# A change to a kernel

A Trainium2 kernel in Tile for eight cores. Each change is traced through the code before it is run; then its result is given, and at the end why.

## The inputs

From the reference program:

~~~python
D_MODEL = 1024
BATCH = 1
SEQ = 512
DEPTH = 2
N_MIXERS = 3
N_A = len(range(0, DEPTH, N_MIXERS))
N_B = len(range(1, DEPTH, N_MIXERS))
N_C = len(range(2, DEPTH, N_MIXERS))
N_SUBLAYERS = 3
N_MOD = 3
CONV_WIDTH = 31
N_HEADS = 16
HEAD_DIM = D_MODEL // N_HEADS
Q_BLOCK = 128
POOL_WINDOWS = (2, 4, 8, 16)
POOL_GROUPS = len(POOL_WINDOWS)
POOL_GROUP_DIM = D_MODEL // POOL_GROUPS
D_FF = ((8 * D_MODEL // 3 + 127) // 128) * 128
EPS = 1e-6
kernel_name = "hybrid_conv_stickbreak_pool_macaron"
_drawn_inputs = setup_float32
def setup_float32(seed: int = 0) -> dict:
    key = jax.random.key(0)
    ks = jax.random.split(key, 26)
    n = lambda k, shape, s: jax.random.normal(k, shape, jnp.float32) * s
    D, F, G = D_MODEL, D_FF, POOL_GROUP_DIM
    return {
        "x": n(ks[0], (BATCH, SEQ, D), 1.0),
        "c": n(ks[1], (BATCH, D), 1.0),
        "cond_w": n(ks[2], (D, D), D ** -0.5),
        "cond_b": n(ks[3], (D,), 0.02),
        "ada_w": n(ks[4], (DEPTH, D, N_SUBLAYERS * N_MOD * D), 0.1 * D ** -0.5),
        "ada_b": n(ks[5], (DEPTH, N_SUBLAYERS * N_MOD * D), 0.02),
        "norm_g": 1.0 + n(ks[6], (DEPTH, N_SUBLAYERS, D), 0.02),
        "ffn_w1": n(ks[7], (DEPTH, 2, D, F), D ** -0.5),
        "ffn_w3": n(ks[8], (DEPTH, 2, D, F), D ** -0.5),
        "ffn_w2": n(ks[9], (DEPTH, 2, F, D), F ** -0.5),
        "a_w_in": n(ks[10], (N_A, D, 2 * D), D ** -0.5),
        "a_b_in": n(ks[11], (N_A, 2 * D), 0.02),
        "a_dw": n(ks[12], (N_A, CONV_WIDTH, D), CONV_WIDTH ** -0.5),
        "a_dw_b": n(ks[13], (N_A, D), 0.02),
        "a_ln_g": 1.0 + n(ks[14], (N_A, D), 0.02),
        "a_ln_b": n(ks[15], (N_A, D), 0.02),
        "a_w_out": n(ks[16], (N_A, D, D), D ** -0.5),
        "a_b_out": n(ks[17], (N_A, D), 0.02),
        "b_w_qkv": n(ks[18], (N_B, D, 3 * D), D ** -0.5),
        "b_q_g": 1.0 + n(ks[19], (N_B, HEAD_DIM), 0.02),
        "b_k_g": 1.0 + n(ks[20], (N_B, HEAD_DIM), 0.02),
        "b_w_o": n(ks[21], (N_B, D, D), D ** -0.5),
        "p_w": n(ks[22], (N_C, POOL_GROUPS, G, G), G ** -0.5),
        "p_b": n(ks[23], (N_C, POOL_GROUPS, G), 0.02),
        "p_scale": 1.0 + n(ks[24], (N_C, D), 0.1),
    }
def setup_float32(seed=0):
    import zlib
    import numpy as np
    out = dict(_drawn_inputs(seed))
    spreads = {}
    factors = {'cond_b': 8.0,
     'a_b_in': 4.394,
     'a_ln_g': 4.194,
     'a_ln_b': 4.71,
     'a_b_out': 2.816,
     'b_q_g': 8.0,
     'b_k_g': 22.63}
    for name, (base, spread) in spreads.items():
        noise = np.random.default_rng([zlib.crc32(name.encode()), seed]).standard_normal(out[name].shape)
        drawn = base * np.exp(spread * noise) if base else spread * noise
        out[name] = __import__('jax').numpy.asarray(drawn.astype(out[name].dtype))
    for name, factor in factors.items():
        out[name] = (out[name] * factor).astype(out[name].dtype)
    return out
def setup_inputs():
    return {k: jnp.asarray(v).astype(jnp.bfloat16) for k, v in setup_float32(0).items()}
~~~

## The kernel

This version passes the check below.

~~~python
import concourse.bass as bass
import concourse.tile as tile
from concourse import mybir
BF = mybir.dt.bfloat16
F32 = mybir.dt.float32
I32 = mybir.dt.int32
AF = mybir.ActivationFunctionType
OP = mybir.AluOpType
AX8 = ("core_a", "core_b", "hbm")
GROUPS = [list(range(8))]
CHUNKS = [256, 256]
EPS = 1e-6
ET = mybir.EngineType
PSUM = bass.MemoryType.PSUM
def input_shard_spec():
    return {
        "cond_w": (None, AX8),
        "cond_b": (AX8,),
        "ada_w": (None, AX8, None),
        "ffn_w1": (None, None, None, AX8),
        "ffn_w3": (None, None, None, AX8),
        "ffn_w2": (None, None, AX8, None),
        "a_dw": (None, None, AX8),
        "a_dw_b": (None, AX8),
    }
def kernel(tc, ins, outs):
    nc = tc.nc
    out = outs[0]
    V, S, P, T_ = nc.vector, nc.scalar, nc.gpsimd, nc.tensor
    starts = [sum(CHUNKS[:i]) for i in range(len(CHUNKS))]
    NC = len(CHUNKS)
    TK = [n // 8 for n in CHUNKS]
    TO = [sum(TK[:i]) for i in range(NC)]
    SYNC = mybir.DependencyInfo(mybir.DependencyClass.Sync, mybir.DependencyReason.DATA)
    def bcl(ap, n):
        return ap.unsqueeze(len(ap.shape)).broadcast_to(list(ap.shape) + [n])
    def bcm(ap, n):
        return ap.unsqueeze(1).broadcast_to([ap.shape[0], n] + list(ap.shape[1:]))
    with (
        tc.tile_pool(name="wp", bufs=1) as wp,
        tc.tile_pool(name="fw", bufs=1) as fw,
        tc.tile_pool(name="hp", bufs=1) as hp,
        tc.tile_pool(name="rp", bufs=1) as rp,
        tc.tile_pool(name="tp", bufs=2) as tp,
        tc.tile_pool(name="sp", bufs=3) as sp,
        tc.tile_pool(name="adp", bufs=3) as adp,
        tc.tile_pool(name="g1", bufs=2, space=PSUM) as g1,
        tc.tile_pool(name="g2", bufs=4, space=PSUM) as g2,
        tc.tile_pool(name="sm", bufs=2, space=PSUM) as sm,
        tc.manual_schedule(engines={ET.PE, ET.Activation, ET.DVE, ET.SP}),
    ):
        st = {"clock": 0.0, "pe": None}
        def mm(*a, **k):
            i = T_.matmul(*a, **k)
            st["pe"] = i.ins
            st["clock"] += max(26.0, 0.5156 * a[2].free_size()) * 1e-3
            return i
        class Bulk(float):
            hold = False
        class Hold(Bulk):
            hold = True
        def run(threads):
            live = [[g, st["clock"], pr, None, False, True] for g, pr in threads]
            while live:
                pump()
                ok = [t for t in live if (t[3]() if t[3] else t[1] <= st["clock"] + 1e-6)]
                if not ok:
                    st["clock"] = min(t[1] for t in live if not t[3])
                    continue
                t = min(ok, key=lambda t: (t[4], t[5], t[2][0]))
                try:
                    d = next(t[0])
                    t[3] = d if callable(d) else None
                    t[4] = isinstance(d, Bulk)
                    t[5] = not (t[4] and d.hold)
                    t[1] = st["clock"] + (0 if callable(d) else d)
                except StopIteration:
                    live.remove(t)
        queue = []
        wd = []
        def load(dst, src, dep=None):
            i = nc.sync.dma_start(dst, src)
            if dep is not None:
                tc.add_manual_dep(i.ins, dep.name, SYNC, reason="pace")
            elif len(wd) >= 4:
                tc.add_manual_dep(i.ins, wd[-4].name, SYNC, reason="throttle")
            wd.append(i.ins)
        def pump(force=False):
            while queue and (force or queue[0][0] <= st["clock"]):
                _, fn = queue.pop(0)
                fn()
        r0 = wp.tile([9, 128], BF, name="r0")
        nc.scalar.dma_start(r0[0:8, :], ins["c"][0].rearrange("(a b) -> a b", b=128))
        nc.scalar.dma_start(r0[8:9, :], ins["cond_b"][:].unsqueeze(0))
        S.preload_act_table(AF.Silu)
        r3 = wp.tile([31, 128], BF, name="r3")
        nc.scalar.dma_start(r3[:, :], ins["a_dw"][0])
        condw = wp.tile([128, 8, 128], BF, name="condw")
        load(condw[:], ins["cond_w"][:, :].rearrange("(k p) f -> p k f", p=128))
        ada_sb = {}
        for l in range(2):
            for s in range(3):
                ada_sb[l, s] = adp.tile([128, 3072], BF, name=f"ada{l}{s}", tag="ada")
        def load_ada(l, s, a, b, dep=None):
            load(ada_sb[l, s][:, a:b], ins["ada_w"][l, :, s * 3072 + a: s * 3072 + b], dep)
        r1 = wp.tile([48, 128], BF, name="r1")
        rb = wp.tile([72, 2, 128], BF, name="rb")
        xn = tp.tile([128, 4, 1024], BF, name="xn", tag="at2", bufs=1)
        def load_x(i, j, dep=None):
            load(xn[:, i:j, :], ins["x"][0, i * 128:j * 128, :].rearrange("(i p) d -> p i d", p=128), dep)
        load_x(0, 1)
        load_x(1, 2)
        load_ada(0, 0, 0, 2048)
        i_ada = wd[-1]
        nc.sync.dma_start(rb[:], ins["ada_b"][:, :].rearrange("l (j p) -> j l p", p=128))
        nc.sync.dma_start(r1[:, :], ins["norm_g"][:, :, :].rearrange("l s (k p) -> (l s k) p", p=128))
        pid = nc.sync.partition_id()
        zer = wp.tile([128, 256], BF, name="zer")
        ident = wp.tile([128, 128], BF, name="ident")
        ones_m = wp.tile([128, 128], BF, name="ones_m")
        neg1 = wp.tile([128, 128], BF, name="neg1")
        ltri = wp.tile([128, 128], BF, name="ltri")
        one = wp.tile([128, 256], BF, name="one")
        msk = wp.tile([128, 2, 256], BF, name="msk")
        nmsk = wp.tile([128, 2, 256], BF, name="nmsk")
        ub = wp.tile([128, 32 + 512], BF, name="ub")
        P.memset(zer[:], 0.0)
        P.affine_select(ident[:], zer[:, 0:128], [[-1, 128]], OP.not_equal, 1.0, base=0, channel_multiplier=1)
        def more_constants():
            P.memset(ones_m[:], 1.0 / 1024.0)
            P.memset(ub[:, 0:32], 0.0)
            P.memset(neg1[:], -1.0)
            P.affine_select(ltri[:], neg1[:], [[-1, 128]], OP.is_gt, 0.0, base=0, channel_multiplier=1)
            P.memset(one[:], 1.0)
            for i in range(2):
                P.affine_select(msk[:, i, :], one[:], [[1, 256]], OP.is_gt, 0.0, base=-128 * i, channel_multiplier=-1)
                P.affine_select(nmsk[:, i, :], zer[:, 0:256], [[1, 256]], OP.is_gt, -1e30, base=-128 * i, channel_multiplier=-1)
        MS = [(0, 128), (128, 256), (256, 352)]
        wbuf = [(fw.tile([128, 2, 8, 352], BF, name=f"w13_{i}"), fw.tile([128, 3, 1024], BF, name=f"w2_{i}")) for i in range(2)]
        def ffn_pieces(l, s):
            w13, w2 = wbuf[s]
            r = []
            for i, nm in enumerate(("ffn_w1", "ffn_w3")):
                v = ins[nm][l, s].rearrange("(k p) f -> p k f", p=128)
                for a, b, k in [(0, 352, 0), (0, 352, 4)]:
                    e_ = k + 4
                    r.append(lambda dep, i=i, a=a, b=b, k=k, e_=e_, v=v: load(w13[:, i, k:e_, a:b], v[:, k:e_, a:b], dep))
            v = ins["ffn_w2"][l, s]
            r.append(lambda dep: load(w2[:, 0:2, :], v[0:256].rearrange("(m p) d -> p m d", p=128), dep))
            r.append(lambda dep: load(w2[0:96, 2, :], v[256:352], dep))
            return r
        f00 = ffn_pieces(0, 0)
        f00[0](None)
        f00[2](i_ada)
        for fn in (f00[1], f00[3], lambda d: load_x(2, 4, d), lambda d: load_ada(0, 0, 2048, 3072, d), f00[4], f00[5]):
            fn(wd[-2])
        xo = wp.tile([64, 1024], BF, name="xo")
        for c in range(NC):
            v = ins["x"][0, starts[c]:starts[c] + CHUNKS[c], :].rearrange("(r t) d -> r t d", t=TK[c])
            nc.sync.dma_start(xo[TO[c]:TO[c] + TK[c], :], v[bass.ds(pid, 1)].rearrange("r t d -> (r t) d"))
        r2 = wp.tile([29, 128], BF, name="r2")
        def small_loads():
            nc.sync.dma_start(r2[0:8, :], ins["a_ln_g"][0].rearrange("(a b) -> a b", b=128))
            nc.sync.dma_start(r2[8:16, :], ins["a_ln_b"][0].rearrange("(a b) -> a b", b=128))
            nc.sync.dma_start(r2[16:24, :], ins["a_b_out"][0].rearrange("(a b) -> a b", b=128))
            nc.sync.dma_start(r2[24:25, :], ins["a_dw_b"][:, :])
            nc.sync.dma_start(r2[25:27, :], ins["a_b_in"][0].rearrange("(w r p) -> r w p", w=2, r=8)[bass.ds(pid, 1)].rearrange("r w p -> (r w) p"))
            for h in range(2):
                nc.sync.dma_start(r2[27:28, h * 64:(h + 1) * 64], ins["b_q_g"][:, :])
                nc.sync.dma_start(r2[28:29, h * 64:(h + 1) * 64], ins["b_k_g"][:, :])
        win = wp.tile([128, 8, 2, 128], BF, name="win")
        wqkv = wp.tile([128, 8, 3, 128], BF, name="wqkv")
        wout = wp.tile([128, 8, 1024], BF, name="wout", tag="wout")
        wo_t = []
        def dyn(dst, src, nw, w):
            v = src.rearrange("(k p) (w r f) -> p k w r f", p=128, w=nw, r=8)
            nc.sync.dma_start(dst, v[:, :, w, bass.ds(pid, 1), :].rearrange("p k r f -> p k (r f)"))
        def wo_piece(k, dep):
            if not wo_t:
                wo_t.append(wp.tile([128, 8, 1024], BF, name="wo", tag="wout"))
            load(wo_t[0][:, k:k + 2, :], ins["b_w_o"][0, k * 128:(k + 2) * 128, :].rearrange("(k p) d -> p k d", p=128), dep)
        def plan():
            r = []
            def at(ts, fns):
                r.extend(zip(ts, fns))
            def adas(l, s):
                return [lambda a=a: load_ada(l, s, a, a + 1536, st["pe"]) for a in (0, 1536)]
            def ffns(l, s):
                return [lambda f=f: f(st["pe"]) for f in ffn_pieces(l, s)]
            at((1, 2), adas(0, 1))
            at((3,), [small_loads])
            at((5, 6.5), [lambda w=w: dyn(win[:, :, w, :], ins["a_w_in"][0], 2, w) for w in range(2)])
            at((8, 10), adas(0, 2))
            at((12, 14, 16, 18), [lambda k=k: load(wout[:, k:k + 2, :], ins["a_w_out"][0, k * 128:(k + 2) * 128, :].rearrange("(k p) d -> p k d", p=128), st["pe"]) for k in range(0, 8, 2)])
            at((20, 22, 24, 26, 28, 30), ffns(0, 1))
            at((32, 33.5), adas(1, 0))
            at((35, 37, 39, 41, 43, 45), ffns(1, 0))
            at((47, 49), adas(1, 1))
            at((51, 53), adas(1, 2))
            at((55, 57, 59), [lambda w=w: dyn(wqkv[:, :, w, :], ins["b_w_qkv"][0], 3, w) for w in range(3)])
            at((61, 63, 65, 67), [lambda k=k: wo_piece(k, st["pe"]) for k in range(0, 8, 2)])
            at((69, 71, 73, 75, 77, 79), ffns(1, 1))
            return r
        def allgather(dst, src, stream, pat="R p f -> S p R f"):
            with tc.collective(replica_groups=GROUPS, shared_outs=[dst], sems=1, stream=stream) as cc:
                (r,) = cc.sems
                inc = cc.remote_dma_broadcast_einops(dst, src, remote_sem=r, repeat=pat)
                cc.wait_inc(r, inc, acquire=[dst])
        def alltoall(dst, src, stream, pat="R p S f -> S p R f"):
            with tc.collective(replica_groups=GROUPS, shared_outs=[dst], sems=1, stream=stream) as cc:
                (r,) = cc.sems
                inc = cc.remote_dma_broadcast_einops(dst, src, remote_sem=r, rearrange=pat)
                cc.wait_inc(r, inc, acquire=[dst])
        def ex(n):
            return 1.0 + 0.0072 * n
        def transposed(rows, n, name):
            ps = sm.tile([128, 128], BF, name="ps_" + name, tag="sm")
            T_.transpose(ps[:, 0:n], rows, ident[0:n, 0:n])
            t = wp.tile([128, n], F32, name=name)
            (V.tensor_copy if name == "v0" else S.copy)(t[:], ps[:, 0:n])
            return t
        v0 = transposed(r0[:, :], 9, "v0")
        cT = wp.tile([128, 8], BF, name="cT")
        V.tensor_copy(cT[:], v0[:, 0:8])
        vdw = transposed(r3[:, :], 31, "vdw")
        V.tensor_scalar(vdw[:], vdw[:], 0.5, None, OP.mult)
        dg = tp.tile([128, 31, 128], BF, name="dg", tag="of", bufs=1)
        dgj = []
        def tap(n):
            for _ in range(n):
                if len(dgj) < 31:
                    j = len(dgj)
                    dgj.append(j)
                    V.tensor_scalar(dg[:, j, :], ident[:], vdw[:, j:j + 1], None, OP.mult)
        tap(16)
        ps = sm.tile([128, 1], F32, name="ps_e", tag="sm")
        for k in range(8):
            mm(ps[:], condw[:, k, :], cT[:, k:k + 1], start=k == 0, stop=k == 7)
        e = wp.tile([128, 1], BF, name="e")
        S.activation(e[:], ps[:], AF.Silu, bias=v0[:, 8:9])
        MOD = {}
        def ada_mm(cols, name):
            n = len(cols)
            ps = sm.tile([128, n], F32, name="ps_" + name, tag="sm")
            for col, (l, s, j) in enumerate(cols):
                mm(ps[:, col:col + 1], ada_sb[l, s][:, j * 128:(j + 1) * 128], e[:], start=True, stop=True)
            part = wp.tile([128, n], F32, name="pt_" + name)
            S.copy(part[:], ps[:])
            got = wp.tile([128, 8, n], F32, name="gt_" + name)
            allgather(got[:], part[:], "mod")
            return got
        def ada_red(got, l, s, j0, n, name):
            m = wp.tile([128, n], F32, name="md_" + name)
            V.tensor_reduce(m[:], got.rearrange("p r n -> p n r"), mybir.AxisListType.X, OP.add)
            V.tensor_add(m[:], m[:], vb[l][:, s * 24 + j0: s * 24 + j0 + n])
            return m
        def set_ss(l, s, m):
            gs = wp.tile([128, 8], F32, name=f"gs{l}{s}")
            V.scalar_tensor_tensor(gs[:], m[:, 8:16], 1.0, v1[:, (l * 3 + s) * 8:(l * 3 + s) * 8 + 8], OP.add, OP.mult)
            MOD[l, s, "sh"], MOD[l, s, "gs"] = m[:, 0:8], gs
        def set_gate(l, s, m):
            gt = wp.tile([128, 8], F32, name=f"gate{l}{s}")
            f = 1.0 if s == 1 else 0.5
            V.tensor_scalar(gt[:], m, f, f, OP.mult, OP.add)
            MOD[l, s, "gate"] = gt
        def newton(y, v):
            V.tensor_scalar(y.bitcast(I32), v.bitcast(I32), -0.5, 1597463007.0, OP.mult, OP.add)
            t = sp.tile(list(y.shape), F32, name="nt", tag="nt")
            u = sp.tile(list(y.shape), F32, name="nu", tag="nu")
            V.tensor_tensor(t[:], y, y, OP.mult)
            V.tensor_tensor(t[:], t[:], v, OP.mult)
            V.tensor_scalar(u[:], t[:], 0.37507803, -1.25126731, OP.mult, OP.add)
            V.tensor_tensor(u[:], u[:], t[:], OP.mult)
            V.scalar_tensor_tensor(y, u[:], 1.87619001, y, OP.add, OP.mult)
        ssx = wp.tile([128, 4], F32, name="ssx")
        rsx = wp.tile([128, 4], F32, name="rsx")
        xT = tp.tile([128, 4, 8, 128], BF, name="xT", tag="hc", bufs=1)
        def xsq(c):
            for i in range(starts[c] // 128, (starts[c] + CHUNKS[c]) // 128):
                j = tp.tile([128, 1024], BF, name="junk", tag="junk", bufs=1)
                S.activation(j[:], xn[:, i, :], AF.Square, accum_out=ssx[:, i:i + 1])
        def xscale(c):
            a, b = starts[c] // 128, (starts[c] + CHUNKS[c]) // 128
            V.tensor_scalar(ssx[:, a:b], ssx[:, a:b], 1.0 / 1024.0, EPS, OP.mult, OP.add)
            newton(rsx[:, a:b], ssx[:, a:b])
            for i in range(a, b):
                V.tensor_scalar(xn[:, i, :], xn[:, i, :], rsx[:, i:i + 1], None, OP.mult)
        def xtrans(c):
            r = []
            for i in range(starts[c] // 128, (starts[c] + CHUNKS[c]) // 128):
                ps = g2.tile([128, 8, 128], BF, name="ps_x", tag="g2")
                for k in range(8):
                    T_.transpose(ps[:, k, :], xn[:, i, k * 128:(k + 1) * 128], ident[:])
                r.append((i, ps))
            return r
        def xmod(r):
            sh, gs = MOD[0, 0, "sh"], MOD[0, 0, "gs"]
            for k in range(8):
                for i, ps in r:
                    o = xT[:, i, k, :]
                    if i % 2:
                        V.tensor_scalar(o, ps[:, k, :], gs[:, k:k + 1], sh[:, k:k + 1], OP.mult, OP.add)
                    else:
                        S.activation(o, ps[:, k, :], AF.Identity, scale=gs[:, k:k + 1], bias=sh[:, k:k + 1])
        xsq(0)
        g00 = ada_mm([(0, 0, j) for j in range(16)], "m00")
        xscale(0)
        vb = [transposed(rb[:, l, :], 72, f"vb{l}") for l in range(2)]
        v1 = transposed(r1[:, :], 48, "v1")
        xt0 = xtrans(0)
        set_ss(0, 0, ada_red(g00[:], 0, 0, 0, 16, "m00"))
        xmod(xt0)
        def xin(c):
            if c:
                yield 3.2
                xsq(c)
                xscale(c)
                yield 3.0
                r = xtrans(c)
                xmod(r)
                yield 2.0
        def h0(c):
            return lambda k: xT[:, starts[c] // 128:(starts[c] + CHUNKS[c]) // 128, k, :]
        def hk(hb):
            return lambda k: hb[:, :, k, :]
        xr = {}
        flag = set()
        st["clock"] = 0.0
        queue.extend(plan())
        SV = {}
        def at_clock(x):
            return max(0.0, x - st["clock"])
        def own_x():
            more_constants()
            for _ in range(5):
                yield 1.0
                tap(3)
            yield 1.5
            ps = sm.tile([128, 8, 64], BF, name="ps_xo", tag="sm")
            for k in range(8):
                T_.transpose(ps[:, k, :], xo[:, k * 128:(k + 1) * 128], ident[0:64, 0:64])
            for c in range(NC):
                xr[c] = wp.tile([128, 8, TK[c]], F32, name=f"xr{c}")
                S.copy(xr[c][:], ps[:, :, TO[c]:TO[c] + TK[c]])
        def taps():
            yield 8.0
            v2 = transposed(r2[:, :], 29, "v2")
            SV["v2"] = v2
            hbb = wp.tile([128, 1], F32, name="hbb")
            V.tensor_scalar(hbb[:], v2[:, 26:27], 0.5, None, OP.mult)
            SV["hbb"] = hbb
            qg = wp.tile([128, 1], F32, name="qg")
            V.tensor_scalar(qg[:], v2[:, 27:28], 0.125, None, OP.mult)
            SV["qg"] = qg
        def mods():
            yield 4.5
            g = ada_mm([(0, 0, j) for j in range(16, 24)], "m00g")
            yield 2.0
            set_gate(0, 0, ada_red(g[:], 0, 0, 16, 8, "m00g")[:])
            flag.add("gate00")
            for l, s, when in ((0, 1, 8.0), (0, 2, 16.0), (1, 0, 40.0), (1, 1, 54.0), (1, 2, 58.0)):
                yield at_clock(when)
                g = ada_mm([(l, s, j) for j in range(24)], f"m{l}{s}")
                yield 3.0
                m = ada_red(g[:], l, s, 0, 24, f"m{l}{s}")
                set_ss(l, s, m)
                set_gate(l, s, m[:, 16:24])
                if (l, s) == (0, 1):
                    gbo = wp.tile([128, 8], F32, name="gbo")
                    V.tensor_tensor(gbo[:], MOD[0, 1, "gate"][:], SV["v2"][:, 16:24], OP.mult)
                    SV["gbo"] = gbo
                flag.add(("mod", l, s))
        HB = {}
        def ffn(l, s, c, h):
            n, T = CHUNKS[c], TK[c]
            w13, w2 = wbuf[s]
            hid = tp.tile([128, 3, n], BF, name="hid", tag=f"hid{c}", bufs=1)
            for m, (a, b) in enumerate(MS):
                M = b - a
                ps = g1.tile([128, 2, n], F32, name="ps_g1", tag="g1")
                for i in range(2):
                    for k in range(8):
                        mm(ps[0:M, i, :], w13[:, i, k, a:b], h(k), start=k == 0, stop=k == 7)
                    if i == 0:
                        yield Hold(0)
                si = tp.tile([128, n], BF, name="si", tag=f"si{c}")
                S.activation(si[0:M, :], ps[0:M, 0, :], AF.Silu)
                V.tensor_tensor(hid[0:M, m, :], si[0:M, :], ps[0:M, 1, :], OP.mult)
                yield Bulk(0)
            if (l, s) == (0, 0):
                yield lambda: "gate00" in flag
            if (l, s) == (1, 1):
                yield lambda: "zheld" not in flag
            gate = MOD[l, 2 * s, "gate"]
            src = tp.tile([128, 8, 8, T], BF, name="rs_s", tag=f"rs_s{c}", bufs=1)
            cp = 512 // n
            na = 8 // cp
            def part(pt, d0, m):
                M = MS[m][1] - MS[m][0]
                for b in range(cp):
                    d = d0 + b
                    mm(pt[:, b, :], w2[0:M, m, d * 128:(d + 1) * 128], hid[0:M, m, :], start=m == 0 and b == 0, stop=m == 2, skip_group_check=True)
            def evict(pt, d0):
                for b in range(cp):
                    d = d0 + b
                    o = src[:, :, d, :]
                    i_ = pt[:, b, :].rearrange("p (r t) -> p r t", t=T)
                    if (d0 // cp) % 2:
                        V.tensor_scalar(o, i_, gate[:, d:d + 1], None, OP.mult)
                    else:
                        S.activation(o, i_, AF.Copy, scale=gate[:, d:d + 1])
            na2 = 2 if na >= 2 else na
            pts = [g2.tile([128, cp, n], F32, name="ps_g2", tag="g2") for _ in range(na2)]
            for m in range(2):
                for a in range(na2):
                    part(pts[a], a * cp, m)
            for a in range(na2):
                part(pts[a], a * cp, 2)
                evict(pts[a], a * cp)
            yield Bulk(0)
            for a in range(na2, na):
                pt = g2.tile([128, cp, n], F32, name="ps_g2", tag="g2")
                for m in range(3):
                    part(pt, a * cp, m)
                evict(pt, a * cp)
                yield Bulk(0)
            got = rp.tile([128, 8, 8 * T], BF, name="rs_d", tag=f"rs_d{c}", bufs=1)
            alltoall(got[:], src[:].rearrange("p r c t -> p r (c t)"), f"c{c}")
            yield 0.7 + ex(8 * T)
            ps = sm.tile([128, 8 * T], F32, name="ps_rs", tag="sm")
            for r in range(8):
                mm(ps[:], ident[:], got[:, r, :], start=r == 0, stop=r == 7)
            xv = xr[c][:].rearrange("p c t -> p (c t)")
            V.tensor_tensor(xv, xv, ps[:], OP.add)
        def rstd(ps, T):
            v = sp.tile([128, T], F32, name="nv", tag="nv")
            V.tensor_scalar(v[:], ps, EPS, None, OP.add)
            r = sp.tile([128, T], F32, name="nr", tag="nr")
            newton(r[:], v[:])
            return r
        def norm_ag(c, l, s, lat):
            T = TK[c]
            sq = tp.tile([128, 8, T], BF, name="sq", tag=f"sq{c}", bufs=1)
            S.activation(sq[:], xr[c][:], AF.Square)
            if ("mod", l, s) not in flag and (l, s) != (0, 0):
                yield lambda: ("mod", l, s) in flag
            xg = tp.tile([128, 8, T], F32, name="xg", tag=f"xg{c}", bufs=1)
            V.tensor_tensor(xg[:], xr[c][:], bcl(MOD[l, s, "gs"][:], T), OP.mult)
            yield lat
            ps = sm.tile([128, T], F32, name="ps_st", tag="sm")
            for k in range(8):
                mm(ps[:], ones_m[:], sq[:, k, :], start=k == 0, stop=k == 7)
            r = rstd(ps[:], T)
            V.tensor_tensor(xg[:], xg[:], bcm(r[:], 8), OP.mult)
            hs = tp.tile([128, 8, T], BF, name="hs", tag=f"hs{c}", bufs=1)
            V.tensor_tensor(hs[:], xg[:], bcl(MOD[l, s, "sh"], T), OP.add)
            hb = hp.tile([128, 8, 8, T], BF, name="hb", tag=f"hb{c}", bufs=1)
            allgather(hb[:].rearrange("p r k t -> p r (k t)"), hs[:].rearrange("p k t -> p (k t)"), f"c{c}")
            HB[c] = hb
            yield Bulk(2.0 + ex(8 * T))
        def conv(c):
            n, T, t0 = CHUNKS[c], TK[c], starts[c]
            v2, hbb, gbo = SV["v2"], SV["hbb"], SV["gbo"]
            h = hk(HB[c])
            ps = g1.tile([128, 2, n], F32, name="ps_in", tag="g1")
            for i in (1, 0):
                for k in range(8):
                    mm(ps[:, i, :], win[:, k, i, :], h(k), start=k == 0, stop=k == 7)
                if i:
                    th = tp.tile([128, n], F32, name="th", tag="th")
                    S.activation(th[:], ps[:, 1, :], AF.Tanh, scale=0.5, bias=hbb[:])
                    yield Hold(0)
            au = tp.tile([128, n], F32, name="au", tag="au")
            V.tensor_scalar(au[:], ps[:, 0, :], v2[:, 25:26], None, OP.add)
            V.scalar_tensor_tensor(ub[:, 32 + t0:32 + t0 + n], th[:], 1.0, au[:], OP.add, OP.mult)
            flag.add(("u", c))
            V.tensor_tensor(xr[c][:], xr[c][:], bcl(gbo[:], T), OP.add)
            yield 1.3
            yield lambda: c == 0 or ("u", c - 1) in flag
            ps = g2.tile([128, n], F32, name="ps_cv", tag="g2")
            for j in range(31):
                mm(ps[:], dg[:, j, :], ub[:, 2 + t0 + j:2 + t0 + j + n], start=j == 0, stop=j == 30)
                if j % 8 == 7:
                    yield Hold(0)
            vs = tp.tile([128, 8, T], BF, name="vs", tag=f"vs{c}", bufs=1)
            S.activation(vs[:].rearrange("p r t -> p (r t)"), ps[:], AF.Identity, bias=v2[:, 24:25])
            vd = tp.tile([128, 8, T], BF, name="vd", tag=f"vd{c}", bufs=1)
            alltoall(vd[:], vs[:], f"c{c}")
            yield 0.7 + ex(T)
            ps = sm.tile([128, T], F32, name="ps_mu", tag="sm")
            for k in range(8):
                mm(ps[:], ones_m[:], vd[:, k, :], start=k == 0, stop=k == 7)
            mu = sp.tile([128, T], F32, name="mu", tag="mu")
            V.tensor_copy(mu[:], ps[:])
            vc = tp.tile([128, 8, T], F32, name="vc", tag=f"xg{c}", bufs=1)
            V.tensor_tensor(vc[:], vd[:], bcm(mu[:], 8), OP.subtract)
            sq = tp.tile([128, 8, T], BF, name="sq", tag=f"sq{c}", bufs=1)
            S.activation(sq[:], vc[:], AF.Square)
            V.tensor_tensor(vc[:], vc[:], bcl(v2[:, 0:8], T), OP.mult)
            yield 1.5
            ps = sm.tile([128, T], F32, name="ps_va", tag="sm")
            for k in range(8):
                mm(ps[:], ones_m[:], sq[:, k, :], start=k == 0, stop=k == 7)
            r = rstd(ps[:], T)
            V.tensor_tensor(vc[:], vc[:], bcm(r[:], 8), OP.mult)
            V.tensor_tensor(vc[:], vc[:], bcl(v2[:, 8:16], T), OP.add)
            sv = tp.tile([128, 8, T], BF, name="sv", tag=f"sv{c}", bufs=1)
            S.activation(sv[:], vc[:], AF.Silu)
            yield 2.6
            ps = g1.tile([128, 8, T], F32, name="ps_wo", tag="g1")
            for d in range(8):
                for k in range(8):
                    mm(ps[:, d, :], wout[:, k, d * 128:(d + 1) * 128], sv[:, k, :], start=k == 0, stop=k == 7)
            y = tp.tile([128, 8, T], F32, name="y", tag=f"y{c}", bufs=1)
            V.tensor_tensor(y[:], ps[:], bcl(MOD[0, 1, "gate"][:], T), OP.mult)
            V.tensor_tensor(xr[c][:], xr[c][:], y[:], OP.add)
        qT = wp.tile([128, 512], BF, name="qT")
        kT = wp.tile([128, 512], BF, name="kT")
        vv = wp.tile([128, 4, 128], BF, name="vv")
        def attn(c):
            n, T, t0 = CHUNKS[c], TK[c], starts[c]
            nt = n // 128
            v2, qg = SV["v2"], SV["qg"]
            hc = tp.tile([128, 8, n], BF, name="hc", tag="hc", bufs=1)
            hv, hb = hc[:].rearrange("p k (r t) -> p k r t", t=T), HB[c][:].rearrange("p r k t -> p k r t")
            V.tensor_copy(hv[:, :, 0:4, :], hb[:, :, 0:4, :])
            S.copy(hv[:, :, 4:8, :], hb[:, :, 4:8, :])
            yield 1.0
            ssq = sp.tile([128, nt, 4], F32, name="ssq", tag=f"ssq{c}", bufs=1)
            pss = []
            for i in range(nt):
                ti = t0 // 128 + i
                ps = g1.tile([128, 384], F32, name="ps_qkv", tag="g1")
                for k in range(8):
                    mm(ps[:], hc[:, k, i * 128:(i + 1) * 128], wqkv[:, k, :, :], start=k == 0, stop=k == 7)
                pss.append(ps)
                s2 = tp.tile([128, 256], F32, name="s2", tag="s2")
                S.activation(s2[:], ps[:, 0:256], AF.Square)
                V.tensor_reduce(ssq[:, i, :], s2[:].rearrange("p (g d) -> p g d", d=64), mybir.AxisListType.X, OP.add)
                S.copy(vv[:, ti, :], ps[:, 256:384])
                if i < nt - 1:
                    yield Hold(0)
            sv_ = ssq[:].rearrange("p a b -> p (a b)")
            V.tensor_scalar(sv_, sv_, 1.0 / 64.0, EPS, OP.mult, OP.add)
            rq = sp.tile([128, nt, 4], F32, name="rq", tag=f"rq{c}", bufs=1)
            newton(rq[:].rearrange("p a b -> p (a b)"), sv_)
            qns = []
            for i in range(nt):
                qn = tp.tile([128, 256], BF, name="qn", tag="qn")
                V.tensor_tensor(qn[:].rearrange("p (g d) -> p g d", d=64), pss[i][:, 0:256].rearrange("p (g d) -> p g d", d=64), bcl(rq[:, i, :], 64), OP.mult)
                qns.append(qn)
            yield 3.0
            for i in range(nt):
                ti = t0 // 128 + i
                pt = sm.tile([128, 256], BF, name="ps_qt", tag="sm")
                T_.transpose(pt[:, 0:128], qns[i][:, 0:128], ident[:])
                T_.transpose(pt[:, 128:256], qns[i][:, 128:256], ident[:])
                V.tensor_scalar(qT[:, ti * 128:(ti + 1) * 128], pt[:, 0:128], qg[:], None, OP.mult)
                V.tensor_scalar(kT[:, ti * 128:(ti + 1) * 128], pt[:, 128:256], v2[:, 28:29], None, OP.mult)
            flag.add(("kv", c))
            yield 0.8
            yield lambda: c == 0 or (("kv", c - 1) in flag and ("at", c - 1) in flag)
            nb = (t0 + n) // 128
            per = 512 // n
            dk = t0 // 128
            zt = {}
            flag.add("zheld")
            for hh in range(2):
                pr = slice(hh * 64, hh * 64 + 64)
                for g in range(0, nb, per):
                    zt[hh, g // per] = g2.tile([128, per, n], F32, name="ps_z", tag="g2")
                for kb in range(nb):
                    mm(zt[hh, kb // per][:, kb % per, :], kT[pr, kb * 128:(kb + 1) * 128], qT[pr, t0:t0 + n], start=kb % per == 0, stop=True, skip_group_check=True)
            s32 = {}
            sbf = {}
            for hh in range(2):
                s32[hh] = tp.tile([128, nb, n], F32, name="s32", tag=f"s32{hh}", bufs=1)
                sbf[hh] = tp.tile([128, nb, n], BF, name="sbf", tag=f"sbf{hh}", bufs=1)
                for g in range(0, nb, per):
                    w = min(per, nb - g)
                    S.activation(s32[hh][:, g:g + w, :], zt[hh, g // per][:, 0:w, :], AF.Softplus)
                if dk:
                    P.tensor_copy(sbf[hh][:, 0:dk, :], s32[hh][:, 0:dk, :])
                V.tensor_tensor(sbf[hh][:, dk:nb, :], s32[hh][:, dk:nb, :], msk[:, 0:nt, 0:n], OP.mult)
            yield 2.5
            at = {}
            for hh in range(2):
                for kb in range(nb):
                    z = zt[hh, kb // per][:, kb % per, :]
                    for jb in range(kb, nb):
                        mm(z, ltri[:] if jb == kb else neg1[:], sbf[hh][:, jb, :], start=False, stop=True, skip_group_check=True)
                    if kb >= dk:
                        mm(z, ident[:], nmsk[:, kb - dk, 0:n], start=False, stop=True, skip_group_check=True)
                for g in range(0, nb, per):
                    w = min(per, nb - g)
                    V.tensor_tensor(s32[hh][:, g:g + w, :], zt[hh, g // per][:, 0:w, :], s32[hh][:, g:g + w, :], OP.subtract)
                at[hh] = tp.tile([128, nb, n], BF, name="at", tag=f"at{hh}", bufs=1)
                S.activation(at[hh][:], s32[hh][:], AF.Exp)
            flag.add(("at", c))
            flag.discard("zheld")
            yield 2.0
            po = g1.tile([128, n], F32, name="ps_o", tag="g1")
            for hh in range(2):
                for kb in range(nb):
                    mm(po[hh * 64:hh * 64 + 64, :], vv[:, kb, hh * 64:hh * 64 + 64], at[hh][:, kb, :], start=kb == 0, stop=kb == nb - 1)
            os_ = tp.tile([128, 8, T], BF, name="os", tag=f"vs{c}", bufs=1)
            V.tensor_copy(os_[:].rearrange("p r t -> p (r t)"), po[:])
            od = tp.tile([128, 8, T], BF, name="od", tag=f"vd{c}", bufs=1)
            alltoall(od[:], os_[:], f"c{c}")
            yield 0.7 + ex(T)
            ps = g1.tile([128, 8, T], F32, name="ps_wo", tag="g1")
            wo = wo_t[0]
            for d in range(8):
                for k in range(8):
                    mm(ps[:, d, :], wo[:, k, d * 128:(d + 1) * 128], od[:, k, :], start=k == 0, stop=k == 7)
            y = tp.tile([128, 8, T], F32, name="y", tag=f"y{c}", bufs=1)
            V.tensor_tensor(y[:], ps[:], bcl(MOD[1, 1, "gate"][:], T), OP.mult)
            V.tensor_tensor(xr[c][:], xr[c][:], y[:], OP.add)
        def chunk(c, pr):
            yield from xin(c)
            yield from ffn(0, 0, c, h0(c))
            yield from norm_ag(c, 0, 1, 1.0)
            pr[0] = (1, c)
            yield from conv(c)
            yield from norm_ag(c, 0, 2, 1.2)
            pr[0] = (2, c)
            yield from ffn(0, 1, c, hk(HB[c]))
            yield from norm_ag(c, 1, 0, 1.0)
            pr[0] = (3, c)
            yield from ffn(1, 0, c, hk(HB[c]))
            yield from norm_ag(c, 1, 1, 1.0)
            pr[0] = (4, c)
            yield from attn(c)
            yield from norm_ag(c, 1, 2, 1.2)
            pr[0] = (5, c)
            yield from ffn(1, 1, c, hk(HB[c]))
            T = TK[c]
            xb = tp.tile([128, 8, T], BF, name="xb", tag=f"xb{c}", bufs=1)
            V.tensor_copy(xb[:], xr[c][:])
            yield 2.0
            ps = sm.tile([T, 1024], BF, name="ps_f", tag="sm")
            for k in range(8):
                T_.transpose(ps[:, k * 128:(k + 1) * 128], xb[:, k, :], ident[:])
            xf = tp.tile([T, 1024], BF, name="xf", tag=f"xf{c}", bufs=1)
            S.copy(xf[:, 0:512], ps[:, 0:512])
            V.tensor_copy(xf[:, 512:1024], ps[:, 512:1024])
            of = tp.tile([T, 8, 1024], BF, name="of", tag="of", bufs=1)
            allgather(of[:], xf[:], f"c{c}")
            nc.sync.dma_start(out[0, starts[c]:starts[c] + CHUNKS[c], :].rearrange("(r t) d -> t r d", t=T), of[:])
        threads = []
        for c in range(NC):
            pr = [(0, c)]
            threads.append((chunk(c, pr), pr))
        threads += [(f(), [(-1, 0)]) for f in (own_x, taps, mods)]
        run(threads)
        pump(True)
~~~

## The check

Each version is built for the chip and then run in the instruction-level simulator with its race detector on. The run must end, and the outputs must be finite and agree with the reference within bounds. A version can fail by a data race, a semaphore race, a deadlock, NaN or inf, wrong values, a read of memory that it has not written, or a refusal by the build. The simulator fills memory that was never written with NaN and refuses most reads of bytes that still belong to an earlier tile. Tile gives a tile its slot at its first write; tiles of one tag take their slots in the order in which the code first writes them, while other ready work may be reordered; a deadlock over slots is found when the kernel is built.

## Change 1, to the kernel above

~~~diff
--- before.py
+++ after.py
@@ -8,7 +8,7 @@
 OP = mybir.AluOpType
 AX8 = ("core_a", "core_b", "hbm")
 GROUPS = [list(range(8))]
-CHUNKS = [256, 256]
+CHUNKS = [128, 128, 128, 128]
 EPS = 1e-6
 ET = mybir.EngineType
 PSUM = bass.MemoryType.PSUM
~~~

### Trace

1. One hunk: `CHUNKS = [256, 256]` becomes four chunks of 128. NC = 4, `starts` = 0, 128, 256, 384, `TK` = 16, `TO` = 0, 16, 32, 48. It resizes every `n`/`T` tile, doubles the `{c}` tags and streams, changes `cp`, `per` and `nt`, and gives `run` four chunk threads. Shared tags `g1` (2 slots), `g2` (4), `sm` (2), `hc` and `of` now serve four chunks.

2. Shapes. `xo` rows 0-16, 16-32, 32-48, 48-64 fill its 64 partitions. In `ffn`, cp = 512//128 = 4 and na = 2, so each `pts` tile is 4*128*4 = 2048 bytes, one bank, and the trailing loop is empty. In `attn`, per = 4, so one `ps_z` bank per head holds up to nb = 4 blocks. `ps_f` is [16, 1024] in bf16, 2048 bytes. All fit.

3. Space. Tags per `c` halve in size and double in number; `s32`, `sbf` and `at` shrink. `xf` keeps 2 KiB per partition and goes from two tags to four, which adds 4 KiB. `of` stays 8*1024*2 = 16 KiB. PSUM pools remain 2 + 4 + 2 = 8 banks. The `s32` and `at` reductions outweigh the growth.

4. Question: how many `ps_g1` tiles can be open at once? `ffn` writes `ps[0:M, 0, :]` with eight matmuls, then `yield Hold(0)`; the `i == 1` matmuls and the readers `S.activation` and `V.tensor_tensor` come only after resumption. An open tile therefore needs later PE instructions before release. `g1` has `bufs=2`, and `manual_schedule` names PE, so PE order is emission order.

5. First trips of `run`, with 8*128-column matmuls costing 8*0.066 = 0.528. At clock 0 the helpers run, then chunk 0 emits its first eight and yields Hold at 0.528. Chunks 1, 2, 3 are fresh, hence non-bulk, and go before it: each meets `yield 3.2` without matmuls, so all three wake at 3.728. Chunk 0 finishes its three `m` trips near 3.17 and waits on `gate00`.

6. At 3.728 chunks 1, 2, 3 run `xsq` and `xscale` in turn. Those do not move the clock, so all three sleep to 6.728. `mods` sets `gate00` near 6.71, and chunk 0 then emits 24 matmuls (1.584) up to about 8.29. `mods` adds 24*0.026 = 0.624, so about 8.92. `xtrans` uses `T_.transpose`, not `mm`, so again no clock moves: all three meet `yield 2.0` and wake together near 10.9. Small slips move all three alike.

7. Middle trip, near 10.9. The key is `(t[4], t[5], t[2][0])`. Chunk 1 is non-bulk: it emits eight matmuls into the first `ps_g1` and becomes Hold, with `t[4]` True. Chunks 2 and 3 still have `t[4]` False, so they precede any Hold. Chunk 2 emits eight into the second `ps_g1`, then chunk 3 emits eight into a third. Only afterwards does Hold ordering resume chunk 1 for its `i == 1` matmuls.

8. Does a slot free for chunk 3? Chunk 0's tiles were closed earlier, so two slots are available; chunks 1 and 2 take them. Chunk 3's first matmul must await release of chunk 1's tile, whose last accessor is the `V.tensor_tensor` reading `ps[0:M, 1, :]`. That reads matmuls placed after chunk 3's in the PE order. PE cannot pass: the Trainium skill's TensorE page says matmuls start and complete in program order, only weight loads being pulled ahead. The cycle closes. With two chunks, chunk 1 woke here alone, so at most two were open.

9. Remaining places. Could weights be overwritten early? `wbuf[1]` is reused by `ffns(1, 1)` from clock 69, while four chunks' stages up to `ffn(0, 1)` need roughly 66 of PE time plus over 3 idle; chunk 3 may read replaced weights. That would be wrong values, but only in a kernel that gets built.

10. `hc` shares a slot with `xT`; chunk 0 reaches `attn` long after chunk 3's stage 0 by the priority order. `zheld` keeps the last `ffn` off `g2` as before. `own_x` makes `xr` near clock 8, ahead of chunk 0's reduction.

11. Weighing: the third open `ps_g1` follows from tied wake times and the sort key, on the one order that is emitted, and is met while slots are assigned. The weight overwrite is borderline and later. The forecast is a deadlock over the `g1` slots, found by the build.

Verdict before the run: it deadlocks (chance of passing: 4 in 100).

### Result

The version deadlocked.

~~~text
concourse.bass_interp.DeadlockException: Deadlock detected!
Tile ps_g1_655 (needed by I-656, InstMatmult from kernel.py::54) is waiting for a slot of tag 'g1' of pool 'g1' (bufs=2); all of that tag's slots are held by ps_g1_611, ps_g1_621.
If the tiles on a line above must be live at the same time, raise bufs= for their tag or give some of them another tag.
Core 0, ins I-657, InstMatmult from kernel.py::54 deadlocked waiting for instruction I-656, InstMatmult from kernel.py::54 to start in instruction I-657
Core 0, ins I-658, InstMatmult from kernel.py::54 deadlocked waiting for instruction I-657, InstMatmult from kernel.py::54 to start in instruction I-658
~~~

## Trying a fix

Steps 7 and 8 found it: ps_g1_611 and ps_g1_621 are the Hold tiles of chunks 1 and 2, ps_g1_655 is chunk 3's, and I-656 its first matmul. No chunk may yield while it owes work on a shared tile; `ps_cv`, `hc`, `qn` and step 9's weights get the same care.

~~~diff
--- before.py
+++ after.py
@@ -86,6 +86,9 @@
                 tc.add_manual_dep(i.ins, wd[-4].name, SYNC, reason="throttle")
             wd.append(i.ins)
+        def drained(t):
+            s = {35: 0, 69: 1}.get(t)
+            return s is None or all(("ff", 0, s, j) in flag for j in range(NC))
         def pump(force=False):
-            while queue and (force or queue[0][0] <= st["clock"]):
+            while queue and (force or queue[0][0] <= st["clock"]) and drained(queue[0][0]):
                 _, fn = queue.pop(0)
                 fn()
@@ -375,4 +378,6 @@
             n, T = CHUNKS[c], TK[c]
             w13, w2 = wbuf[s]
+            if l == 1:
+                yield lambda: all(("ff", 0, s, j) in flag for j in range(NC))
             hid = tp.tile([128, 3, n], BF, name="hid", tag=f"hid{c}", bufs=1)
             for m, (a, b) in enumerate(MS):
@@ -382,6 +387,4 @@
                     for k in range(8):
                         mm(ps[0:M, i, :], w13[:, i, k, a:b], h(k), start=k == 0, stop=k == 7)
-                    if i == 0:
-                        yield Hold(0)
                 si = tp.tile([128, n], BF, name="si", tag=f"si{c}")
                 S.activation(si[0:M, :], ps[0:M, 0, :], AF.Silu)
@@ -425,4 +428,5 @@
                 evict(pt, a * cp)
                 yield Bulk(0)
+            flag.add(("ff", l, s, c))
             got = rp.tile([128, 8, 8 * T], BF, name="rs_d", tag=f"rs_d{c}", bufs=1)
             alltoall(got[:], src[:].rearrange("p r c t -> p r (c t)"), f"c{c}")
@@ -470,5 +474,4 @@
                     th = tp.tile([128, n], F32, name="th", tag="th")
                     S.activation(th[:], ps[:, 1, :], AF.Tanh, scale=0.5, bias=hbb[:])
-                    yield Hold(0)
             au = tp.tile([128, n], F32, name="au", tag="au")
             V.tensor_scalar(au[:], ps[:, 0, :], v2[:, 25:26], None, OP.add)
@@ -481,6 +484,4 @@
             for j in range(31):
                 mm(ps[:], dg[:, j, :], ub[:, 2 + t0 + j:2 + t0 + j + n], start=j == 0, stop=j == 30)
-                if j % 8 == 7:
-                    yield Hold(0)
             vs = tp.tile([128, 8, T], BF, name="vs", tag=f"vs{c}", bufs=1)
             S.activation(vs[:].rearrange("p r t -> p (r t)"), ps[:], AF.Identity, bias=v2[:, 24:25])
@@ -526,5 +527,4 @@
             V.tensor_copy(hv[:, :, 0:4, :], hb[:, :, 0:4, :])
             S.copy(hv[:, :, 4:8, :], hb[:, :, 4:8, :])
-            yield 1.0
             ssq = sp.tile([128, nt, 4], F32, name="ssq", tag=f"ssq{c}", bufs=1)
             pss = []
@@ -547,5 +547,5 @@
             qns = []
             for i in range(nt):
-                qn = tp.tile([128, 256], BF, name="qn", tag="qn")
+                qn = tp.tile([128, 256], BF, name="qn", tag=f"qn{c}", bufs=nt)
                 V.tensor_tensor(qn[:].rearrange("p (g d) -> p g d", d=64), pss[i][:, 0:256].rearrange("p (g d) -> p g d", d=64), bcl(rq[:, i, :], 64), OP.mult)
                 qns.append(qn)
~~~

Every `g1` tile is now read before its thread yields, so two slots suffice. `g2` holds at most two `ps_z` and two `ps_g2`. `qn` grows from 1 KiB to 2 KiB, below what `s32` and `at` gave back. The loads at 35 and 69 wait until all chunks have read the old weights, and layer 1 waits likewise. The main risk left is a fixed load time that a chunk reaches too early, or a fault in the four streams. Chance of passing: 77 in 100.

The patched version passed the check.

The pass confirms that closing every `g1` tile before a yield lifts the deadlock; the patched version was not run on a chip. It cures the fault and keeps four chunks, giving up the mid-tile pauses in `ffn` and `conv` and one sleep in `attn`; each layer-1 `ffn` now also waits until every chunk has finished with the layer-0 weights of its buffer. The hunks for `ps_cv`, `hc`, `qn` and the weights are not proven singly. "No chunk may yield" is too strong: `attn` still holds `ps_z` across `yield 2.5`. Its `if i < nt - 1` pause returns once `nt` exceeds 1.

## Why change 1 failed

The rule, from the code and the message: a slot is not reused until its tile's last access, and PE keeps emission order. Tiles half filled at a yield may fill all the slots, but no further tile of the tag may be opened by PE work emitted before one of them is finished. With two chunks, only chunk 1 ran the delayed start, while chunk 0 was past its `ps_g1` trips, so at most two stood open.

On a chip. The build stops while the instructions are being ordered, so no program exists and nothing reaches a chip.

The trace in hindsight. The forecast was right, and by the true cause: steps 7 and 8 decided it. Recounted, the waking times 3.728, 6.728 and 10.9 hold, as do 8.29 and 8.92.

Step 10 is false in "`own_x` makes `xr` near clock 8": its five one-unit waits end at 5.168, and `yield 1.5` brings it to 6.668, still ahead of chunk 0's reduction.

Step 7 omits that `mods` and chunk 0's reduction run between chunks 2 and 3; this changes nothing, since neither resumes a held tile.

The result settles the count of open tiles. Step 9's overwrite of `wbuf[1]` stays unsettled: the patched version returned right values with four chunks, but it makes those loads wait for the readers. Step 10 on `hc` rested on a guess about priorities; the pass agrees with it, though with a changed `attn`.

To carry over. When a change adds cooperative threads that share the slots of a tag under a fixed engine order, count how many tiles can be open at once, with accesses still to be emitted after a yield, using the scheduler's wake times and sort key. Where each open tile still owes work on the ordered engine that opens the next one, as on PE here, that count, the tile being opened included, must not exceed `bufs`.
